# A change to a kernel

A Trainium2 kernel in raw Bass. Each change is traced through the code before it is run; then its result is given, and at the end why.

## The inputs

From the reference program:

~~~python
D_MODEL = 1024
BATCH = 1
SEQ = 256
DEPTH = 2
HEAD_DIM = 64
A_HEADS = 8
A_KV_HEADS = 2
A_GROUP = A_HEADS // A_KV_HEADS
A_WINDOW = 128
A_BLOCK = 128
A_BAND_BLOCKS = 3
B_HEADS = 8
GRID_W = 64
B_MAX_ROWS = 8
B_WIN_C = 16
B_QBLOCK_C = 16
B_KBAND_C = 32
FFN_HIDDEN = -(-8 * D_MODEL // (3 * 256)) * 256
ROPE_THETA = 10000.0
EPS = 1e-6
NEG = -1e30
A_Q_W = A_HEADS * HEAD_DIM
A_KV_W = A_KV_HEADS * HEAD_DIM
B_W = B_HEADS * HEAD_DIM
IN_WIDTHS = [A_Q_W, A_KV_W, A_KV_W, B_W, B_W, B_W, D_MODEL, D_MODEL]
IN_COLS = sum(IN_WIDTHS)
IN_SPLITS = np.cumsum(IN_WIDTHS)[:-1].tolist()
N_HEADS_A = 8
HEAD_DIM_A = 64
D_A = N_HEADS_A * HEAD_DIM_A
ATTN_PATTERNS = ((128, 1), (512, 4), (2048, 16))
ATTN_BLOCK = 128
NUM_BUCKETS = 32
MAX_DISTANCE = 2048
N_HEADS_M = 4
HEAD_DIM_M = 128
D_M = N_HEADS_M * HEAD_DIM_M
CONV_K = 4
MLSTM_CHUNK = 128
P_IN = 3 * D_A + 2 * D_M
D_FF = 2816
N_EXPERTS = 8
TOP_K = 2
D_FF_E = 3584
N_DENSE = (DEPTH + 1) // 2
N_MOE = DEPTH // 2
def setup_inputs(seed=0):
    out = dict(first_inputs(seed))
    for name, value in second_inputs(seed + 1).items():
        if name != "x":
            out[name + "_2"] = value
    return out
def setup_inputs(seed=0):
    import zlib
    import numpy as np
    out = dict(_drawn_inputs(seed))
    spreads = {}
    factors = {'attn_norm_g': 7.415,
     'q_norm_a': 8.0,
     'k_norm_a': 8.0,
     'sink_a': 8.0,
     'q_norm_b': 8.0,
     'k_norm_b': 8.0,
     'rel_bias_b': 2.836,
     'rel_bias_2': 3.507,
     'b_gate_2': 8.0,
     'conv_b_2': 8.0,
     'm_norm_g_2': 25.453,
     'router_b_2': 8.0}
    for name, (base, spread) in spreads.items():
        noise = np.random.default_rng([zlib.crc32(name.encode()), seed]).standard_normal(out[name].shape)
        drawn = base * np.exp(spread * noise) if base else spread * noise
        out[name] = __import__('jax').numpy.asarray(drawn.astype(out[name].dtype))
    for name, factor in factors.items():
        out[name] = (out[name] * factor).astype(out[name].dtype)
    return out
~~~

## The kernel

This version passes the check below. Parts that the changes do not touch are left out, as marked.

~~~python
import concourse.bass as bass
from concourse import mybir
from contextlib import ExitStack
import math
import numpy as np
NEG = -1e30
EPS = 1e-6
LN_EPS = 1e-5
ALPHA = 4.0 ** 0.25
NRAW = 3
NSET = 3
SLOT = 2048
# ... lines 13 to 63 left out
def slot_words(s):
    if s == "mlstm":
        return 8 * 128 + 4 * 128 + 96
    return sum((r1 - r0) * (c1 - c0) for _, _, r0, r1, c0, c1 in s)
# ... lines 68 to 116 left out
    def at(self, *key):
        return self.sem, self.value[key] if self.counted else self.value.get(key, 0)
    def now(self):
        return self.sem, self.n
class Groups:
    def __init__(self, banks, full, out):
        self.banks, self.full_sem, self.out_sem = banks, full, out
        self.number, self.at, self.uses, self.emptied = {}, 0, [0] * 8, []
    def again(self):
        self.at, self.uses = 0, [0] * 8
    def skip(self, n):
        self.at += n
    def take(self, engine, *key):
        b = self.at % 8
        self.at += 1
        self.number[key] = b, self.uses[b]
        if self.uses[b]:
            engine.wait_ge(self.out_sem[b], self.uses[b])
        self.uses[b] += 1
        return self.banks[b]
    def bank(self, *key):
        return self.banks[self.number[key][0]]
# ... lines 139 to 141 left out
        b, use = self.number[key]
# ... lines 143 to 147 left out
        b, use = self.number[key]
# ... lines 149 to 154 left out
    def wait_ge(self, sem, value):
        return self
# ... lines 157 to 159 left out
    def wait_ge(self, sem, value):
        if self.passed.get(id(sem), 0) < value:
            self.passed[id(sem)] = value
            self.q.wait_ge(sem, value)
# ... lines 164 to 168 left out
def first_slot(l, part):
    return BASE[l] + part
# ... lines 171 to 174 left out
class Stream:
    def __init__(self):
# ... lines 177 to 180 left out
        self.half = [sum(r1 - r0 for _, _, r0, r1, _, _ in s[:1]) // 2 if s != "mlstm" else 0 for s in plan]
        self.source, at = [], 0
# ... lines 183 to 194 left out
        self.place, self.before, self.turn = [], [], []
# ... lines 196 to 211 left out
def program(nc, x_d, pos_d, ws_d, vec_d, row_d, ln_d, rel_d, relb_d, rw_d, cst_d, one_d, lnc_d, out_d):
# ... lines 213 to 219 left out
    with ctx:
# ... lines 221 to 241 left out
        def at(name, offset, n, dt=f32):
            assert offset + n <= 22016
            return nc.alloc_sbuf_tensor_at(name, [128, n], dt, offset=arena_at + 4 * offset)
# ... lines 245 to 260 left out
        XH, XL = at("XH", 7168, 2048, f32r), at("XL", 9216, 2048, f32r)
# ... lines 262 to 269 left out
        banks = [ctx.enter_context(nc.psum_tensor(f"bank{i}", [128, 512], f32)) for i in range(8)]
# ... lines 271 to 284 left out
        both = [(n + str(t), c) for t in range(2) for n, c in
                (("ss", 2), ("ms", 1), ("rs", 1), ("st", 12), ("ag", 2), ("ve", 1), ("rv", 1))]
# ... lines 287 to 331 left out
        part = signal("part")
# ... lines 333 to 350 left out
        groups = Groups(banks, *([ctx.enter_context(nc.semaphore(f"s_{n}{i}")) for i in range(8)]
                                 for n in ("full", "out")))
# ... lines 353 to 355 left out
        T, A, V, G, S = (Engine(q) for q in (nc.tensor, nc.scalar, nc.vector, nc.gpsimd, nc.sync))
        def t_mm(o, l, r, start, stop):
            return T.q.matmul(o, l, r, start=start, stop=stop)
# ... lines 359 to 366 left out
        def t_turn_x(b, t):
            src = LB[0][:, 1024 * t:1024 * t + 1024] if b < 4 else XV[:, t, :]
            T.wait_ge(*ident_in.at())
            for c4 in range(2):
# ... lines 371 to 374 left out
                room = groups.take(T, "h", b, t, c4)
# ... lines 376 to 387 left out
        def t_first_products(s, b, n, keys, between, third):
            def ready(k, t):
                return out("h", b, t, k // 4)
            for t in range(2):
                room = groups.take(T, *keys[t])
# ... lines 393 to 401 left out
        def t_tokens(s, lhs, ready, n, keys):
            step_k = 8 if n <= 256 else 4
            rooms = {}
            for i, k0 in enumerate(range(0, 8, step_k)):
                for t, key in enumerate(keys):
                    if i == 0:
                        rooms[t] = groups.take(T, *key)
# ... lines 409 to 414 left out
        def t_features(s, kt, cols, width, sides, keys):
            w = weights(s, kt, cols, width)
            for side, key in zip(sides, keys):
                room = groups.take(T, *key)
# ... lines 419 to 427 left out
        def t_gate(l, j, parts=(0, 1)):
            s = gate_slot(l, j)
            w = weights(s, 8, 2, 128)
            room = groups.take(T, "gate", l, j) if 0 in parts else groups.bank("gate", l, j)
# ... lines 432 to 441 left out
        def t_mix(l):
# ... lines 443 to 447 left out
            for j in range(4):
                s = first_slot(l, MIX if l < 2 else BR) + j
                w = weights(s, 4, 2, 256)
                rooms = [groups.take(T, "mix", l, j, c) for c in range(2)]
# ... lines 452 to 463 left out
        def t_down(s, src, ready, kts, name, i, tiles, after_first=None, tail=None, between=()):
            rooms = {}
            def rows(t, s_, k, k0, halves=(0, 1)):
                w = weights(s_, 2, 1, 1024)
                for h in halves:
                    if k == 0:
                        rooms[t, h] = groups.take(T, name, i, t, h)
# ... lines 471 to 515 left out
        def t_swiglu(s, lhs, ready, chunks, tiles, i, between=(), first=None):
            left = []
            def turn():
                for c, t, n in left:
                    T.wait_ge(*out("gu", i, c, t))
                    room = groups.take(T, "tu", i, c, t)
# ... lines 522 to 526 left out
            for c, (c0, c1) in enumerate(chunks):
                n = c1 - c0
                if first and c == 0:
                    rooms = {}
                    def third(t, ready):
                        rooms[t] = groups.take(T, "gu", i, 0, t)
# ... lines 533 to 535 left out
                    t_first_products(s, 2 * i + 1, n, [("gg", i, 0, t) for t in range(2)], first, third)
# ... lines 537 to 550 left out
        def t_scores(l, a, t, q, k, n, ready):
            for h2 in range(4):
                room = groups.take(T, "sc", l, a, t, h2)
                h0 = 4 * (h2 // 2) + h2 % 2
                for i in range(2):
                    for mark in ready(h0 + 2 * i):
                        T.wait_ge(*mark)
                    ins = t_mm(room[:, 256 * i:256 * i + n], q(h0 + 2 * i, t), k(h0 + 2 * i)[:, 0:n], True, True)
                ins.then_inc(*groups.fill("sc", l, a, t, h2))
        def t_turn_p(l, a, t, heads, kts, done):
            blocks = [(h, i) for h in range(heads) for i in range(kts)]
            for c in range(0, len(blocks), 4):
                room = groups.take(T, "pt", l, a, t, c // 4)
# ... lines 564 to 568 left out
        def t_values(l, a, t, heads, kts, v, ready):
            per = 4
            for r in range(heads // per):
                room = groups.take(T, "pv", l, a, t, r)
                for h in range(per * r, per * r + per):
                    for i in range(kts):
# ... lines 575 to 578 left out
                        ins = t_mm(room[:, o:o + 128], PT[:, c:c + 128], v(h, i), i == 0, i == kts - 1)
                ins.then_inc(*groups.fill("pv", l, a, t, r))
        def t_turn_o(l, a, t, o, ready):
            room = groups.take(T, "to", l, a, t)
# ... lines 583 to 588 left out
        def t_fold(l, name, n, src, ready):
            for c2 in range(n // 256):
                room = groups.take(T, "fold", l, name, c2)
                for c in (2 * c2, 2 * c2 + 1):
# ... lines 593 to 597 left out
                ins.then_inc(*groups.fill("fold", l, name, c2))
        def t_flip(l, src, j, n, ready):
            T.wait_ge(*cst_in.at())
            T.wait_ge(*ready)
            for c in range(n // 512):
                room = groups.take(T, "flip", l, c)
                t_mm(room[:, :], j, src[:, 512 * c:512 * c + 512], True, True).then_inc(*groups.fill("flip", l, c))
        def t_normed(l):
            return lambda k, t: out("h", 2 * l, t, k // 4)
        def t_block_one(l):
            s = BASE[l]
            def kva(t, ready):
                room = groups.take(T, "kva", l, t)
# ... lines 611 to 613 left out
            if l == 0:
                room = groups.take(T, "table")
                T.wait_ge(*small_in.at())
                t_mm(room[0:8, 0:384], PT[0:32, 384:392], PT[0:32, 0:384], True, True).then_inc(*groups.fill("table"))
# ... lines 618 to 673 left out
        def t_feed_forward(l, s_hidden, s_down):
            turn = t_swiglu(s_hidden, HV, lambda k, t: out("h", 2 * l + 1, t, k // 4), F_CHUNKS, 2, l,
                            first=lambda: t_turn_x(2 * l + 1, 1))
            t_down(s_down, FV, lambda k, t: out("tu", l, k // 4, t), 22, "dn", l, 2, turn,
                   tail=lambda: t_turn_x(2 * l + 2, 0))
        def t_block_two(l):
# ... lines 680 to 719 left out
            def heads(name, w, src, ready):
                for h2 in range(2):
                    room = groups.take(T, name, l, h2)
                    for h in (2 * h2, 2 * h2 + 1):
                        T.wait_ge(*ready(h))
                        ins = t_mm(room[:, 256 * (h % 2):256 * (h % 2) + 256], w(h), src[:, 256 * h:256 * h + 256],
# ... lines 726 to 728 left out
            for t in range(2):
                room = groups.take(T, "mvt", l, t)
                for h in range(4):
                    ins = t_mm(room[:, 128 * h:128 * h + 128], XM[:, 256 * h + 128 * t:256 * h + 128 * t + 128],
# ... lines 733 to 736 left out
            room = groups.take(T, "if", l)
            n = 0
            for name, src in (("mv", VM), ("mq", QM), ("mk", KM)):
                for h in range(4):
                    T.wait_ge(*out(name, l, h // 2))
                    w = wif[:, 4 * ("mq", "mk", "mv").index(name) + h, :]
                    ins = t_mm(room[0:8, 0:256], w, src[:, 256 * h:256 * h + 256], n == 0, n == 11)
# ... lines 744 to 746 left out
            room = groups.take(T, "ift", l)
# ... lines 748 to 753 left out
            room = groups.take(T, "bc", l)
            T.wait_ge(*inputs.at(l))
            t_mm(room[:, 0:4], tri, FLV[:, 0, :], True, True)
            t_mm(room[:, 4:8], ones, FLV[:, 0, :], True, False)
            t_mm(room[:, 4:8], tri, FLV[:, 1, :], False, True).then_inc(*groups.fill("bc", l))
            T.wait_ge(*forgets.at(l))
            for h2 in range(2):
                room = groups.take(T, "rw", l, h2)
                for h in (2 * h2, 2 * h2 + 1):
                    o = 256 * (h % 2)
                    def col(v, t, c):
                        return v[:, t, c:c + 1].to_broadcast([128, 128])
                    t_mm(room[:, o:o + 128], col(IF, 0, h), ident, True, False)
                    t_mm(room[:, o:o + 128], col(FNV, 0, h), tri, False, True)
                    t_mm(room[:, o + 128:o + 256], col(IF, 1, h), ident, True, False)
                    t_mm(room[:, o + 128:o + 256], col(FNV, 0, h), ones, False, False)
                    ins = t_mm(room[:, o + 128:o + 256], col(FNV, 1, h), tri, False, True)
                ins.then_inc(*groups.fill("rw", l, h2))
            for t in range(2):
                n = 128 * (t + 1)
                for h2 in range(2):
                    room = groups.take(T, "ms", l, t, h2)
                    for h in (2 * h2, 2 * h2 + 1):
                        ins = t_mm(room[:, 256 * (h % 2):256 * (h % 2) + n],
                                   QM[:, 256 * h + 128 * t:256 * h + 128 * t + 128], KM[:, 256 * h:256 * h + n],
                                   True, True)
                    ins.then_inc(*groups.fill("ms", l, t, h2))
                t_gate(l, 5, (t,))
            for t in range(2):
                t_turn_o(l, "a", t, O, [out("pv", l, "c", t, r) for r in range(2)])
            for t in range(2):
                t_turn_p(l, "m", t, 4, t + 1, lambda l, a, t, h: out("ms", l, t, h // 2))
                t_gate(l, 6, (t,))
                t_values(l, "m", t, 4, t + 1, lambda h, i: VT[:, 512 * i + 128 * h:512 * i + 128 * h + 128],
                         lambda i: out("mvt", l, i))
            t_gate(l, 7)
            for t in range(2):
                t_turn_o(l, "m", t, O2, [onorm.at(l, t)])
            t_mix(l)
# ... lines 793 to 802 stand in the diff
                    T.wait_ge(*part.at("h", 7, t, k // 4))
                    t_mm(room[:, 0:16], HV[0][:, k, 128 * t:128 * t + 128], RWS[:, 16 * k:16 * k + 16], k == 0, False)
                for k in range(8):
                    T.wait_ge(*out("h", 7, t, k // 4))
                    ins = t_mm(room[:, 0:8], HV[1][:, k, 128 * t:128 * t + 128], RWS[:, 16 * k:16 * k + 8], False, k == 7)
                ins.then_inc(*groups.fill("rt", t))
            se = sm["se"]
            room = groups.take(T, "pos")
# ... lines 811 to 818 stand in the diff
            t_mm(room[:, 0:8], ones, se[:, 0:8], True, False)
            t_mm(room[:, 0:8], ones, se[:, 8:16], False, True).then_inc(*groups.fill("most"))
        def t_gather(p):
            def move(c2, v):
                room = groups.take(T, "ga", p, v, c2)
                for t in range(2):
                    T.wait_ge(*((tokens_in if v else part).at(*([t] if v else ["xs", t]))))
                    for i in range(2):
                        T.wait_ge(*selr.at(2 * p + i, t))
                for j in range(2):
                    for t in range(2):
                        a = 1024 * t + 256 * c2 + 128 * j
                        ins = t_mm(room[:, 256 * j:256 * j + 256], (XL if v else XH)[:, a:a + 128],
                                   SELR[:, 256 * t:256 * t + 256], t == 0, t == 1)
                ins.then_inc(*groups.fill("ga", p, v, c2))
            return [lambda c2=c2, v=v: move(c2, v) for c2 in range(4) for v in range(2)]
        def t_turn_sel(p):
            room = groups.take(T, "sel", p)
            for i in range(2):
                for t in range(2):
                    T.wait_ge(*select.at(2 * p + i, t))
                    a = 256 * i + 128 * t
                    ins = T.q.transpose(room[:, a:a + 128], SEL[:, a:a + 128], ident)
            ins.then_inc(*groups.fill("sel", p))
        def t_scatter(e, t):
            a = 256 * (e % 2) + 128 * t
            w = SELT[:, a:a + 128]
            T.wait_ge(*out("sel", e // 2))
            for h in range(2):
                room = groups.take(T, "sca", e, t, h)
# ... lines 849 to 860 stand in the diff
                if e % 2 == 0:
                    between += [lambda: t_turn_sel(e // 2)]
                elif e % 8 < 7:
                    later = t_gather(e // 2 + 1)
                    sixth = later[5]
                    def past():
                        groups.skip(2)
                        sixth()
                    later[5] = past
                turn = t_swiglu(expert_slot(e), GV[e % 2], lambda k, t: out("ga", e // 2, 1, k // 2),
# ... lines 871 to 878 stand in the diff
                t_mm(banks[7][:, :], PT[:, 1024:1152], PT[:, 1024:1536], True, True)
        def tensor_front():
            t_warm()
            t_turn_x(0, 0)
            for l in range(2):
                t_block_one(l)
# ... lines 885 to 891 stand in the diff
                a_at[0] += 1
                if not stream.split[n]:
                    continue
                half = stream.words[n] // 2
                A.wait_ge(landed[stream.place[n]], 16 * stream.turn[n])
                if c >= NSET:
                    A.wait_ge(*freed[c - NSET])
                for i in range(2):
                    A.q.activation(sets[c % NSET][0][:, half * i:half * i + half],
                                   raws[stream.place[n]][:, half * i:half * i + half],
                                   ACT.Copy).then_inc(*hi.mark(n, i))
        def a_copy(dst, key, n, scale=1.0):
            A.wait_ge(*full(*key))
            A.q.activation(dst, groups.bank(*key)[:, 0:n], ACT.Copy, scale=scale).then_inc(*groups.empty(*key))
        def a_part(dst, src, *key):
            A.wait_ge(*full(*key))
            A.q.activation(dst, src, ACT.Copy, scale=1.0).then_inc(*part.mark(*key))
        def a_turn_x(b, t):
            for c4 in range(2):
                a_part(HV[0][:, 4 * c4:4 * c4 + 4, 128 * t:128 * t + 128],
                       groups.bank("h", b, t, c4)[:, :].rearrange("p (c n) -> p c n", c=4), "h", b, t, c4)
        def a_turn_o(l, a, t, dst):
            a_part(dst[0][:, :, 128 * t:128 * t + 128],
                   groups.bank("to", l, a, t)[:, :].rearrange("p (c n) -> p c n", c=4), "to", l, a, t)
        def a_square(b, t):
            if b < 4:
                for h in range(2):
                    if b == 0:
# ... lines 920 to 934 left out
        def a_gate(l, j):
            room = groups.bank("gate", l, j)
# ... lines 937 to 962 left out
        def a_mix(l):
            s = first_slot(l, MIX if l < 2 else BR)
            for j in range(4):
                a_hi(s + j + 2)
                for f in (2 * j, 2 * j + 1):
                    A.wait_ge(*merged.at(l, f))
                    A.q.activation(MH[:, 256 * f:256 * f + 256], GT[:, 512 * f:512 * f + 256], ACT.Copy,
                                   scale=1.0).then_inc(*part.mark("mix", l, f))
# ... lines 971 to 998 left out
        def a_swiglu(s, chunks, tiles, i, dst, between=(), first=None):
            left = []
            def turn():
                for c, t, n, f in left:
                    a_part(dst[0][:, f:f + n // 128, 128 * t:128 * t + 128],
                           groups.bank("tu", i, c, t)[:, 0:n].rearrange("p (c k) -> p c k", k=128), "tu", i, c, t)
                left.clear()
            between = list(between)
            for c, (c0, c1) in enumerate(chunks):
                n = c1 - c0
                for a in range(2):
                    if first and c == 0 and a == 0:
                        a_hi(s + 2)
                        first()
# ... lines 1013 to 1016 left out
                    elif first and c == 0:
                        continue
                    else:
                        for _ in range(1 if n <= 256 else 2):
# ... lines 1021 to 1025 left out
                for t in range(tiles):
# ... lines 1027 to 1029 left out
                    A.q.activation(TT[t][:, 0:n], groups.bank("gg", i, c, t)[:, 0:n],
# ... lines 1031 to 1033 left out
        def a_feed_forward(l, s_hidden, s_down):
            turn = a_swiglu(s_hidden, F_CHUNKS, 2, l, FV, first=lambda: a_turn_x(2 * l + 1, 1))
# ... lines 1036 to 1106 left out
        def a_block_two(l):
# ... lines 1108 to 1124 left out
            for c in range(2):
                a_hi(s + Z2 + c + 2)
                A.wait_ge(*full("z", l, c))
                A.q.activation(ZT[:, 512 * c:512 * c + 512], groups.bank("z", l, c)[:, :], ACT.Tanh,
# ... lines 1129 to 1173 left out
            for t in range(2):
                A.wait_ge(*out("to", l, "m", t))
                A.q.activation(OB[0][:, :, 128 * t:128 * t + 128],
                               O2[:, 512 * t:512 * t + 512].rearrange("p (c n) -> p c n", c=4), ACT.Copy,
                               scale=1.0).then_inc(*part.mark("om", l, t))
            a_hi(s + BR + 2)
            a_mix(l)
            a_gain_load(2 * l + 1)
            a_down(s + OUT2, 4, 2 * l + 1)
            if l == 2:
                a_feed_forward(l, s + HID2, s + DOWN2)
        def a_router():
            def tokens(t):
                A.wait_ge(*normed.at(7, t, 1))
                A.q.activation(XH[:, 1024 * t:1024 * t + 1024], XV[:, t, :], ACT.Copy,
                               scale=1.0).then_inc(*part.mark("xs", t))
            tokens(0)
            a_turn_x(7, 1)
            tokens(1)
            A.wait_ge(*top.at(3, "c", 1))
            A.q.dma_start(BIAS[:, 0:2048], bass.AP(ln_d.tensor, 3 * 2048, [[0, 128], [1, 2048]])
                          ).then_inc(*ln_in.mark(8))
        def a_gates():
            for t in range(2):
                A.wait_ge(*gap.at(t))
                A.q.activation(sm[f"d{t}"], sm[f"d{t}"], ACT.Exp).then_inc(*gap_exp.mark(t))
        def a_gather(p):
            def move(c2, v):
                A.wait_ge(*full("ga", p, v, c2))
                A.q.activation((GL if v else GH)[:, :].rearrange("p (i c n) -> p c i n", i=2, c=8)[:, 2 * c2:2 * c2 + 2],
# ... lines 1204 to 1216 stand in the diff
                if e % 2 == 0:
                    between += [lambda: a_copy(SELT[:, :], ("sel", e // 2), 512)]
                elif e % 8 < 7:
                    later = a_gather(e // 2 + 1)
                turn = a_swiglu(expert_slot(e), E_CHUNKS, 1, ("e", e), EV, between)
                for j in range(14):
                    a_hi(expert_slot(e) + 28 + j + 2)
                    if j == 0:
                        turn()
                    if 3 <= j < 3 + len(later):
                        later[j - 3]()
                for h in range(2):
                    a_part(YH[:, 512 * h:512 * h + 512], groups.bank("dn", ("e", e), 0, h)[:, :], "dn", ("e", e), 0, h)
        def scalar_front():
            A.q.dma_start(GR, bass.AP(ln_d.tensor, 8192, [[0, 128], [1, 1024]])).then_inc(*g_first.mark(0))
            A.q.dma_start(CST[:, 0:128], cst_d[:, 0:128]).then_inc(*ident_in.mark())
            a_square(0, 0)
            a_hi(0)
            a_turn_x(0, 0)
            a_square(0, 1)
            a_hi(1)
            for l in range(2):
                a_block_one(l)
            A.wait_ge(*small_in.at())
            A.q.activation(RWV[:, :, 0, :], RW[:, :].rearrange("p (k n) -> p k n", k=8), ACT.Copy, scale=1.0).then_inc(*part.mark("rw"))
# ... lines 1242 to 1248 stand in the diff
                v_at[0] += 1
                if not stream.split[n]:
                    continue
                half = stream.words[n] // 2
                wh, wl = sets[c % NSET]
                raw = raws[stream.place[n]]
                for i in range(2):
                    V.wait_ge(*hi.at(n, i))
                    V.q.tensor_tensor(wl[:, half * i:half * i + half], raw[:, half * i:half * i + half],
                                      wh[:, half * i:half * i + half].bitcast(f32),
                                      ALU.subtract).then_inc(*lo.mark(n, i))
        def v_copy(dst, key, n, scale=None):
            V.wait_ge(*full(*key))
            if scale is None:
                V.q.tensor_copy(dst, groups.bank(*key)[:, 0:n]).then_inc(*groups.empty(*key))
            else:
                V.q.tensor_scalar(dst, groups.bank(*key)[:, 0:n], scale, None,
                                  ALU.mult).then_inc(*groups.empty(*key))
        def v_rest(dst, src, *key):
            V.wait_ge(*part.at(*key))
            V.q.tensor_tensor(dst[1], src, dst[0].bitcast(f32), ALU.subtract).then_inc(*groups.empty(*key))
        def v_turn_x(b, t):
            for c4 in range(2):
                v_rest([d[:, 4 * c4:4 * c4 + 4, 128 * t:128 * t + 128] for d in HV],
                       groups.bank("h", b, t, c4)[:, :].rearrange("p (c n) -> p c n", c=4), "h", b, t, c4)
        def v_turn_o(l, a, t, dst):
            v_rest([d[:, :, 128 * t:128 * t + 128] for d in dst],
                   groups.bank("to", l, a, t)[:, :].rearrange("p (c n) -> p c n", c=4), "to", l, a, t)
# ... lines 1277 to 1331 left out
        def v_add_x(name, l, t, h, scale):
# ... lines 1333 to 1342 left out
            V.q.scalar_tensor_tensor(o, groups.bank(name, l, t, h)[:, :], scale, o, ALU.mult,
# ... lines 1344 to 1357 left out
        def v_swiglu(s, chunks, tiles, i, dst, between=(), first=None):
            left = []
            def turn():
                for c, t, n, f in left:
                    v_rest([d[:, f:f + n // 128, 128 * t:128 * t + 128] for d in dst],
                           groups.bank("tu", i, c, t)[:, 0:n].rearrange("p (c k) -> p c k", k=128), "tu", i, c, t)
                left.clear()
            between = list(between)
            for c, (c0, c1) in enumerate(chunks):
                n = c1 - c0
                for a in range(2):
                    if first and c == 0 and a == 0:
                        v_lo(s + 2)
                        first()
# ... lines 1372 to 1375 left out
                    elif first and c == 0:
                        continue
                    else:
                        for _ in range(1 if n <= 256 else 2):
# ... lines 1380 to 1384 left out
                for t in range(tiles):
# ... lines 1386 to 1389 left out
                    V.q.tensor_tensor(TU[t][:, 0:n], TT[t][:, 0:n], groups.bank("gu", i, c, t)[:, 0:n],
# ... lines 1391 to 1393 left out
        def v_feed_forward(l, s_hidden, s_down):
            turn = v_swiglu(s_hidden, F_CHUNKS, 2, l, FV, first=lambda: v_turn_x(2 * l + 1, 1))
# ... lines 1396 to 1398 left out
        def v_rope_tables():
# ... lines 1400 to 1412 left out
            for _ in range(3):
# ... lines 1414 to 1475 left out
        def v_scores(l, a, t, n, bias, sinks=None):
            L = LB[t]
            mx, nm = (sm[f"{x}{a}{t}"] for x in ("mx", "nm"))
            for h2 in range(4):
                room = groups.bank("sc", l, a, t, h2)
# ... lines 1481 to 1505 left out
        def v_values(l, a, t, o, scale, ready):
            V.wait_ge(*ready)
            for r in range(2):
                room = groups.bank("pv", l, a, t, r)[:, :].rearrange("p (h c d) -> p h c d", h=4, c=2)
# ... lines 1510 to 1516 left out
                else:
                    own = groups.bank("pv", l, a, t, r)[:, :].rearrange("p (a x d) -> p a x d", a=2, x=4)[:, :, 0:4:3, :]
# ... lines 1519 to 1528 left out
        def v_mix(l):
            s = first_slot(l, MIX if l < 2 else BR)
            for j in range(4):
                v_lo(s + j + 2)
                for c in range(2):
# ... lines 1534 to 1537 left out
                    V.q.scalar_tensor_tensor(g, g, 1.0, groups.bank("mix", l, j, c)[:, :], ALU.add,
# ... lines 1539 to 1541 left out
                    V.wait_ge(*part.at("mix", l, f))
# ... lines 1543 to 1545 left out
        def v_block_one(l):
# ... lines 1547 to 1553 left out
            if l == 0:
                v_rope_tables()
                V.wait_ge(*full("table"))
                V.q.tensor_tensor(PT[0:8, 512:896], groups.bank("table")[0:8, 0:384], PT[0:8, 512:896],
# ... lines 1558 to 1574 left out
            for c in range(6):
                V.wait_ge(*full("flip", l, c))
                V.q.tensor_tensor(BIAS[:, 512 * c:512 * c + 512].rearrange("p (a k) -> p a k", k=64),
                                  groups.bank("flip", l, c)[:, :].rearrange("p (a k) -> p a k", k=64),
# ... lines 1579 to 1635 left out
        def v_block_two(l):
# ... lines 1637 to 1680 left out
            V.q.tensor_copy(IFT[0:8, :], groups.bank("if", l)[0:8, 0:256]).then_inc(*groups.empty("if", l))
            v_gate(l, 3)
            V.wait_ge(*full("ift", l))
            V.q.tensor_tensor(IF, groups.bank("ift", l)[:, 0:16].rearrange("p (t n) -> p t n", t=2),
# ... lines 1685 to 1694 left out
            V.q.tensor_copy(BC, groups.bank("bc", l)[:, 0:8]).then_inc(*groups.empty("bc", l))
            for t in range(2):
                n, L = 128 * (t + 1), LB[t]
                mx, nm, gd, nq, rq = (sm[f"{x}m{t}"] for x in ("mx", "nm", "gd", "nq", "rq"))
                for h in range(4):
                    V.wait_ge(*full("rw", l, h // 2))
                    ins = V.q.tensor_tensor_reduce(
                        L[:, 256 * h:256 * h + n], groups.bank("rw", l, h // 2)[:, 256 * (h % 2):256 * (h % 2) + n],
# ... lines 1703 to 1712 left out
                for h in range(4):
# ... lines 1714 to 1716 left out
                    ins = V.q.scalar_tensor_tensor(
                        L[:, 256 * h:256 * h + n], groups.bank("ms", l, t, h // 2)[:, o:o + n], 128 ** -0.5,
# ... lines 1719 to 1732 left out
            for t in range(2):
# ... lines 1734 to 1737 left out
                V.q.tensor_tensor(o.rearrange("p (h d) -> p h d", h=4),
                                  groups.bank("pv", l, "m", t, 0)[:, :].rearrange("p (h d) -> p h d", h=4),
# ... lines 1740 to 1760 left out
            for t in range(2):
# ... lines 1762 to 1764 left out
                for h in range(4):
                    ins = V.q.scalar_tensor_tensor(
                        o[:, 128 * h:128 * h + 128], groups.bank("to", l, "m", t)[:, 128 * h:128 * h + 128],
# ... lines 1768 to 1770 left out
            for t in range(2):
                o = O2[:, 512 * t:512 * t + 512]
                V.wait_ge(*part.at("om", l, t))
# ... lines 1774 to 1782 left out
        def v_chosen(t):
            logit, rank = sm[f"lo{t}"], sm[f"rk{t}"]
            room = groups.bank("rt", t)
            V.wait_ge(*full("rt", t))
            V.q.tensor_tensor(logit, room[:, 0:8], ROW[:, 288:296], ALU.add).then_inc(*step.mark())
            V.wait_ge(*step.now())
            V.q.tensor_tensor(logit, logit, room[:, 8:16], ALU.add).then_inc(*groups.empty("rt", t))
            V.wait_ge(*out("rt", t))
# ... lines 1791 to 1802 left out
        def v_tokens(t):
            V.wait_ge(*part.at("xs", t))
            V.q.tensor_tensor(XL[:, 1024 * t:1024 * t + 1024], XV[:, t, :],
                              XH[:, 1024 * t:1024 * t + 1024].bitcast(f32), ALU.subtract).then_inc(*tokens_in.mark(t))
        def v_router():
# ... lines 1808 to 1817 left out
            V.q.tensor_tensor(POS, groups.bank("pos")[:, 0:16], sm["se"], ALU.mult).then_inc(*groups.empty("pos"))
# ... lines 1819 to 1827 left out
        def v_gates():
# ... lines 1829 to 1835 left out
            V.q.tensor_reduce(most, groups.bank("most")[:, 0:8], AX.X, ALU.max).then_inc(*groups.empty("most"))
            V.wait_ge(*out("most"))
            V.q.tensor_scalar(FLAG[:, :], most, 128.0, None, ALU.is_gt).then_inc(*flag.mark())
        def v_gates_end():
            for t in range(2):
                d, a1 = (sm[f"{n}{t}"] for n in ("d", "a1"))
                V.wait_ge(*gap_exp.at(t))
                V.q.tensor_tensor(d, d, sm["se"][:, 8 * t:8 * t + 8], ALU.mult).then_inc(*step.mark())
                V.wait_ge(*step.now())
                V.q.tensor_reduce(a1, d, AX.X, ALU.add).then_inc(*step.mark())
                V.wait_ge(*step.now())
                V.q.reciprocal(a1, a1).then_inc(*step.mark())
                V.wait_ge(*step.now())
                V.q.tensor_scalar(GW[:, 8 * t:8 * t + 8], d, a1[:, 0:1], None, ALU.mult).then_inc(*gate_done.mark(t))
        def v_choose(e, mark):
            p = e // 2
            V.wait_ge(*out("pos"))
            if p:
                V.wait_ge(*(out("ga", p - 1, 1, 3) if mark is selr else out("sel", p - 1)))
            for t in range(2):
                if mark is selr:
                    dst = SELR[:, 256 * t + 128 * (e % 2):256 * t + 128 * (e % 2) + 128]
                else:
                    dst = SEL[:, 256 * (e % 2) + 128 * t:256 * (e % 2) + 128 * t + 128]
                V.q.tensor_scalar(dst, CST[:, C_ROW:C_ROW + 128], 128.0 * (e // 8) + 1.0,
                                  POS[:, 8 * t + e % 8:8 * t + e % 8 + 1], ALU.add, ALU.is_equal).then_inc(*mark.mark(e, t))
        def v_scatter(e, t):
            V.wait_ge(*gate_done.at(t))
            for h in range(2):
                o = XV[:, t, 512 * h:512 * h + 512]
                V.wait_ge(*full("sca", e, t, h))
# ... lines 1867 to 1879 stand in the diff
                if e == 0:
                    between += [lambda: None, v_gates_end]
                if e % 2 and e % 8 < 7:
                    between += [lambda x=x, m=m: v_choose(x, m) for m in (selr, select) for x in (e + 1, e + 2)]
                turn = v_swiglu(expert_slot(e), E_CHUNKS, 1, ("e", e), EV, between)
                for j in range(14):
                    v_lo(expert_slot(e) + 28 + j + 2)
                    if j == 0:
                        turn()
# ... lines 1889 to 1896 stand in the diff
            v_norm(0, 0, lambda h: V.wait_ge(*x_in[0].at()))
            v_lo(0)
            v_turn_x(0, 0)
            v_norm(0, 1, lambda h: V.wait_ge(*x_in[1].at()))
            v_lo(1)
            for l in range(2):
                v_block_one(l)
            V.wait_ge(*part.at("rw"))
            V.q.tensor_tensor(RWV[:, :, 1, :], RW[:, :].rearrange("p (k n) -> p k n", k=8),
                              RWV[:, :, 0, :].bitcast(f32), ALU.subtract).then_inc(*router_split.mark())
# ... lines 1907 to 1913 stand in the diff
                for h in range(2):
                    V.wait_ge(*out("sca", 15, t, h))
        def vector_tail():
            for t in range(2):
                v_layer_norm(8, t, BIAS, lambda h: V.wait_ge(*out("sca", 7, t, h)))
        def g_power(o, x):
            G.wait_ge(*power.at())
            return G.q.tensor_tensor(o, x, PW[:, 0:x.shape[1]], ALU.pow)
        def g_norm(b):
            for t in range(2):
                G.wait_ge(*mean.at(b, t))
                o, x = ("rs", "ms") if b < 4 else ("rv", "ve")
                g_power(sm[f"{o}{t}"], sm[f"{x}{t}"]).then_inc(*root.mark(b, t))
        def g_turns(l):
            for j in range(2):
                G.wait_ge(*trig.at(j))
            G.wait_ge(*small_in.at())
            for t in range(2):
                for w in range(2):
                    g = ROW[:, 128 * l + 64 * w:128 * l + 64 * w + 64]
                    base = 256 * t + 128 * w
                    for hf in range(2):
                        a = base + 32 * hf
                        G.q.tensor_tensor(CS[:, a:a + 32], TRIG[:, 128 + 32 * t:160 + 32 * t],
                                          g[:, 32 * hf:32 * hf + 32], ALU.mult)
                        a = base + 64 + 32 * hf
                        ins = G.q.tensor_tensor(CS[:, a:a + 32], TRIG[:, 64 + 32 * t:96 + 32 * t],
                                                g[:, 32 - 32 * hf:64 - 32 * hf], ALU.mult)
# ... lines 1942 to 1988 left out
        def s_slot(n):
# ... lines 1990 to 2004 left out
            elif r.startswith("spare"):
                S.wait_ge(*full("rt", 1))
# ... lines 2007 to 2030 left out
                        for t in range(2):
                            for h in range(2):
                                S.wait_ge(*out("dn", 0, t, h))
                    for i in range(2):
                        S.q.dma_start(QT[64 * i:64 * i + 64, 0:3072].rearrange("p (h k) -> p h k", h=48),
                                      bass.AP(relb_d.tensor, (2 * l + i) * 48 * 127, [[1, 64], [127, 48], [1, 64]])
                                      ).then_inc(*bias_in.mark(l))
                if n == BASE[2] + 5:
                    S.wait_ge(*scr_out.at())
                    for t in range(2):
                        for h in range(2):
                            S.wait_ge(*out("dn", 1, t, h))
                    S.q.dma_start(GT[:, 0:2048].rearrange("p (h k) -> p h k", h=8),
                                  bass.AP(scr.tensor, 0, [[1, 128], [384, 8], [1, 256]])).then_inc(*bias_in.mark(2))
        def sync_rest():
            for n in range(expert_slot(8), expert_slot(16)):
                s_slot(n)
        def sync_tail():
            for t in range(2):
                for h in range(2):
                    S.wait_ge(*normed.at(8, t, h))
                    S.q.dma_start(out_d[0, 128 * t:128 * t + 128, 512 * h:512 * h + 512],
                                  XV[:, t, 512 * h:512 * h + 512]).then_inc(*final_out.mark())
            S.wait_ge(*final_out.now())
            S.wait_ge(*scr_out.at())
        def front():
            until[0] = expert_slot(8) - 1
            tensor_front()
            scalar_front()
# ... lines 2060 to 2065 stand in the diff
            a_experts(1)
            vector_rest()
            sync_rest()
        def tail():
            vector_tail()
            g_norm(8)
# ... lines 2072 to 2077 stand in the diff
        for x in signals:
            x.counted, x.n = True, 0
        groups.again()
        a_at[0], v_at[0] = 0, 0
        engines = (T, A, V, G, S)
        for e in engines:
            e.q, e.passed = e.queue, {}
        front()
# ... lines 2086 to 2091 stand in the diff
        for e, passed in zip(engines, before):
            e.passed = passed
        tail()
def kernel(**inputs):
    import numpy as _np
    import concourse.bacc as _bacc
    from concourse import mybir as _mybir
    from concourse.bass_utils import run_bass_kernel_spmd as _run
    I = {k: _np.asarray(v) for k, v in inputs.items()}
    def tiles(w):
        return w.reshape(w.shape[0] // 128, 128, w.shape[1]).transpose(1, 0, 2)
    def lay(s, l):
        if s != "mlstm":
            return _np.stack([tiles(I[n][idx][128 * r0:128 * r1, c0:c1]) for n, idx, r0, r1, c0, c1 in s], axis=2)
        return _np.concatenate([I["w_qk_m_2"][l].reshape(8, 128, 128).transpose(1, 0, 2).reshape(128, -1),
                                I["w_v_m_2"][l].transpose(1, 0, 2).reshape(128, -1),
                                tiles(I["w_if_2"][l]).reshape(128, -1)], axis=1)
    ws = _np.concatenate([lay(s, l).ravel() for f in (layer_one_slots, layer_two_slots) for l in range(2)
                          for s in f(l)])
    def cols(a):
        return a.reshape(-1, 128).T
    twice = lambda a: _np.concatenate([a, a])
    vec = _np.ascontiguousarray(_np.concatenate(
        [cols(I[n]) for n in ("b_gate_2", "conv_w_2", "conv_b_2", "m_norm_g_2")]
        + [_np.stack([twice(I[n][l]) for l in range(2) for n in ("q_norm_b", "k_norm_b")], axis=1)], axis=1))
    row = _np.concatenate([I["q_norm_a"][0], I["k_norm_a"][0], I["q_norm_a"][1], I["k_norm_a"][1],
                           I["sink_a"].ravel(), I["b_if_2"].ravel(), I["router_b_2"].ravel()])
    ln = _np.concatenate([_np.stack([I["ln_g_2"], I["ln_b_2"]], axis=2).ravel(),
# ... lines 2120 to 2138 left out
~~~

## The check

Each version is built for the chip and then run in the instruction-level simulator with its race detector on. The run must end, and the outputs must be finite and agree with the reference within bounds. A version can fail by a data race, a semaphore race, a deadlock, NaN or inf, wrong values, a read of memory that it has not written, or a refusal by the build. The simulator fills memory that was never written with NaN and refuses most reads of bytes that still belong to an earlier tile. The race detector takes semaphore waits and drains, with what follows from them, as order. Queue order serves between TensorE's matmuls and transposes, except in the row-tile case below; on another engine it does not order a compute instruction's write after an earlier compute instruction's read, whatever the distance. It also counts as data races, when nothing orders them, two engines on one PSUM bank and 32-partition quadrant, reads included; two matmuls from different row tiles of one tiling mode into one bank and quadrant; and two Pool instructions in which different Q7 cores both read or both write the same 16 partitions, the cores being counted from each operand's start partition. A wait on an engine's compute instruction covers its earlier compute instructions. Most reads of SBUF or PSUM bytes last written under another tensor's name are refused, padding included.

## Change 1, to the kernel above

~~~diff
--- before.py
+++ after.py
@@ -793,10 +793,16 @@
             t_down(s + OUT2, MV, lambda k, t: mixed.at(l, k), 8, "wo", l, 2, tail=lambda: t_turn_x(2 * l + 1, 0))
             if l == 2:
                 t_feed_forward(l, s + HID2, s + DOWN2)
+        def t_idle(room, n):
+            T.wait_ge(*part.at("xs", 0))
+            for _ in range(n):
+                t_mm(room[:, 128:512], XH[:, 0:128], XH[:, 0:384], True, True)
         def t_router():
             for t in range(2):
                 if t == 1:
+                    t_idle(room, 12)
                     t_turn_x(7, 1)
+                    t_idle(room, 2)
                 room = groups.take(T, "rt", t)
                 T.wait_ge(*router_split.at())
                 for k in range(8):
@@ -811,8 +817,10 @@
             T.wait_ge(*chosen.at(0))
             t_mm(room[:, 0:8], tri, se[:, 0:8], True, True)
             t_mm(room[:, 8:16], ones, se[:, 0:8], True, False)
+            t_idle(groups.bank("rt", 0), 7)
             T.wait_ge(*chosen.at(1))
             t_mm(room[:, 8:16], tri, se[:, 8:16], False, True).then_inc(*groups.fill("pos"))
+            t_idle(groups.bank("rt", 0), 4)
         def t_most():
             se = sm["se"]
             room = groups.take(T, "most")
@@ -849,12 +857,13 @@
                 T.wait_ge(*out("dn", ("e", e), 0, h))
                 t_mm(room[:, :], w, YH[:, 512 * h:512 * h + 512], True, False)
                 t_mm(room[:, :], w, YL[:, 512 * h:512 * h + 512], False, True).then_inc(*groups.fill("sca", e, t, h))
-        def t_experts(page):
-            for go in t_gather(4 * page):
-                go()
-            if page == 0:
+        def t_experts(page, first=0, last=8):
+            if first == 0:
+                for go in t_gather(4 * page):
+                    go()
+            if page == 0 and first == 0:
                 t_most()
-            for e in range(8 * page, 8 * page + 8):
+            for e in range(8 * page + first, 8 * page + last):
                 between, later = [], []
                 if e % 8:
                     between += [lambda t=t: t_scatter(e - 1, t) for t in range(2)]
@@ -871,8 +880,9 @@
                                 E_CHUNKS, 1, ("e", e), between)
                 t_down(expert_slot(e) + 28, EV, lambda k, t: out("tu", ("e", e), k // 4, 0), 28, "dn", ("e", e), 1, turn,
                        between=later)
-            for t in range(2):
-                t_scatter(8 * page + 7, t)
+            if last == 8:
+                for t in range(2):
+                    t_scatter(8 * page + 7, t)
         def t_warm():
             T.wait_ge(*zeroed.at())
             for _ in range(5):
@@ -885,7 +895,7 @@
             for l in (2, 3):
                 t_block_two(l)
             t_router()
-            t_experts(0)
+            t_experts(0, last=7)
         def a_hi(s):
             while a_at[0] <= min(s, until[0]):
                 n, c = a_at[0], stream.number[a_at[0]]
@@ -1204,13 +1214,14 @@
                                groups.bank("ga", p, v, c2)[:, :].rearrange("p (c i n) -> p c i n", c=2, i=2), ACT.Copy,
                                scale=1.0).then_inc(*groups.empty("ga", p, v, c2))
             return [lambda c2=c2, v=v: move(c2, v) for c2 in range(4) for v in range(2)]
-        def a_experts(page):
-            for go in a_gather(4 * page):
-                go()
-            if page == 0:
+        def a_experts(page, first=0, last=8):
+            if first == 0:
+                for go in a_gather(4 * page):
+                    go()
+            if page == 0 and first == 0:
                 a_hi(expert_slot(0) + 2)
                 a_gates()
-            for e in range(8 * page, 8 * page + 8):
+            for e in range(8 * page + first, 8 * page + last):
                 between, later = [], []
                 if e % 8:
                     between += [lambda: None] * 2
@@ -1242,7 +1253,7 @@
             for l in (2, 3):
                 a_block_two(l)
             a_router()
-            a_experts(0)
+            a_experts(0, last=7)
         def v_lo(s):
             while v_at[0] <= min(s, until[0]):
                 n, c = v_at[0], stream.number[v_at[0]]
@@ -1867,13 +1878,13 @@
                 V.wait_ge(*(out("sca", e - 1, t, h) if e else scaled.at("dn", 3)))
                 V.q.scalar_tensor_tensor(o, groups.bank("sca", e, t, h)[:, :], GW[:, 8 * t + e % 8:8 * t + e % 8 + 1],
                                          o, ALU.mult, ALU.add).then_inc(*groups.empty("sca", e, t, h))
-        def v_experts(page):
-            if page:
+        def v_experts(page, first=0, last=8):
+            if page and first == 0:
                 for e in (8, 9):
                     v_choose(e, selr)
                 for e in (8, 9):
                     v_choose(e, select)
-            for e in range(8 * page, 8 * page + 8):
+            for e in range(8 * page + first, 8 * page + last):
                 between = []
                 if e % 8:
                     between += [lambda t=t, e=e: v_scatter(e - 1, t) for t in range(2)]
@@ -1889,8 +1900,9 @@
                 for h in range(2):
                     v_rest([d[:, 512 * h:512 * h + 512] for d in (YH, YL)], groups.bank("dn", ("e", e), 0, h)[:, :],
                            "dn", ("e", e), 0, h)
-            for t in range(2):
-                v_scatter(8 * page + 7, t)
+            if last == 8:
+                for t in range(2):
+                    v_scatter(8 * page + 7, t)
         def vector_front():
             V.q.memset(PT[:, 1024:1536], 0.0).then_inc(*zeroed.mark())
             V.q.memset(PW, -0.5).then_inc(*power.mark())
@@ -1907,7 +1919,7 @@
             for l in (2, 3):
                 v_block_two(l)
             v_router()
-            v_experts(0)
+            v_experts(0, last=7)
         def vector_rest():
             v_experts(1)
             for t in range(2):
@@ -2060,6 +2072,10 @@
             vector_front()
             pool_front()
             sync_front()
+        def last_expert():
+            t_experts(0, first=7)
+            a_experts(0, first=7)
+            v_experts(0, first=7)
         def rest():
             until[0] = expert_slot(16) - 1
             t_experts(1)
@@ -2072,6 +2088,7 @@
             sync_tail()
         a_at, v_at = [0], [0]
         front()
+        last_expert()
         rest()
         tail()
         assert sorted(groups.emptied) == sorted(groups.number.values())
@@ -2086,6 +2103,7 @@
         for e in engines:
             e.wait_ge(*flag.at())
         heavy = nc.values_load(FLAG[0:1, 0:1], min_val=0, max_val=1)
+        last_expert()
         before = [dict(e.passed) for e in engines]
         with nc.If(heavy):
             rest()
~~~

### Trace

1. The diff, hunk by hunk.
 - New `t_idle(room, n)`: waits `part.at("xs", 0)`, then n matmuls into `room[:, 128:512]` from `XH[:, 0:128]` and `XH[:, 0:384]`, with no increment.
 - `t_router`, t == 1: `t_idle(room, 12)` before `t_turn_x(7, 1)` and `t_idle(room, 2)` after it. They touch one PSUM bank.
 - "pos" part: 7 idles on `groups.bank("rt", 0)` after `chosen.at(0)`, and 4 after the "pos" fill.
 - `t_experts`, `a_experts`, `v_experts`: `first`/`last` parameters; the gather, `t_most`, `a_gates` and the choose of 8 and 9 run only at first == 0; the final scatter only at last == 8.
 - The fronts stop at `last=7`; new `last_expert()` runs expert 7 on T, A, V.
 - Planning pass: front, last_expert, rest, tail. Emission: last_expert after `values_load` and before `before` and the `If`.

2. Operands of `t_idle`. The output is 384 fp32 columns at 128, bytes 512 to 2047 of a 2 KiB bank: one bank. The stationary operand is 128 columns and the moving one 384, both f32r in SBUF, as in `t_gather`, which also reads `XH` in f32r. Who writes the bytes first? `tokens(0)` writes `XH[:, 0:1024]` and marks `("xs", 0)`, and `t_idle` waits for that. The read covers 0:384, inside it, under the same name. The read is closed.

3. Does the wait hang? `tokens(0)` on A waits only `normed.at(7, t, 1)` with t = 0, the norm of token tile 0. It stands before `a_turn_x(7, 1)`, and nothing in it needs T's later turn of tile 1. No cycle appears.

4. Which bank is `room` at t == 1? In trip t = 0, `room = groups.take(T, "rt", t)` gives the bank of `("rt", 0)`. It is filled by 8 matmuls on `room[:, 0:16]` and 8 on `room[:, 0:8]`, the last with `ins.then_inc(*groups.fill("rt", t))`. The name is not reassigned until the take for t = 1 after both idles, as `t_turn_x` has its own local `room`. So all 14 idles go to the bank of `("rt", 0)`, all four quadrants.

5. Do the idles spoil the logits' values? Each has start True, which by the Trainium skill's PSUM page clears the written bits of the whole bank and not its data. The rt 0 sums are complete by then, so columns 0:16 keep their values. No wrong values arise this way.

6. Who reads that bank? `v_chosen(0)`: `V.wait_ge(*full("rt", t))`, then `V.q.tensor_tensor(logit, room[:, 0:8], ROW[:, 288:296], ALU.add)`, and after `step.now()` the second add on `room[:, 8:16]` with `groups.empty("rt", t)`. Vector reads of all 128 partitions in the same bank. The columns are disjoint from 128:512, but the check counts bank and quadrant, and the Trainium skill's PSUM page says disjoint columns of one bank × quadrant still collide.

7. Does anything order these reads before the 12 idles? T's waits after the rt 0 fill and before the idles: only `part.at("xs", 0)`. That comes from A, which waited for normed 7, tile 0. `v_chosen(0)` itself needs the rt 0 fill, which stands just ahead on T's queue. T does not wait `out("rt", 0)` or `chosen.at(0)` there. The read-before-idle order is absent for the first twelve.

8. Could the reads be ordered after the idles instead? `full("rt", 0)` is incremented before them, so that wait does not cover them. The body of `v_router` (1808 to 1817) is left out, so the place of `v_chosen(0)` among V's work is taken case by case.
 - `v_chosen(0)` ahead of `v_turn_x(7, 1)`: V has no shown wait on a T instruction later than the rt 0 fill. The 12 idles and the reads are unordered.
 - `v_chosen(0)` after `v_turn_x(7, 1)`: its `v_rest` waits `part.at("h", 7, 1, c4)`, marked by A after the full of that turn, and T issued that turn after the 12 idles. A wait on an engine's compute instruction covers its earlier compute instructions, so the 12 come before the reads. The 2 idles are issued after the turn's last fill, so the turn does not cover them. Does T hold them for the reads? Their only explicit wait is "xs" 0, and `t_turn_x` needs V's norm, which in this case precedes the turn.

9. In the second case, what would cover the two? A V wait on `full("rt", 1)` or later on T ahead of `v_chosen(0)` would. The shown wait on `full("rt", 1)` is in `v_chosen(1)`. T's "pos" part waits `chosen.at(0)` and then `chosen.at(1)`, which points to tile 0 first. So under either placement one idle group meets the Vector reads without order; only an unseen wait could remove it.

10. The later idles: the 7 stand after `chosen.at(0)`. `v_chosen(0)` has `V.wait_ge(*out("rt", t))` after its reads, and the chosen mark should follow, so the reads of that bank are over. The 4 follow `chosen.at(1)`. The bank's index is passed by takes h, h, rt 1, pos, and rt 0's number does not come round within these four takes. These close.

11. The expert split. T: front runs e = 0 to 6, whose e = 6 trip queues scatter of 5; e = 7 queues `t_scatter(e - 1, t)` of 6, and with last == 8 scatter of 7 follows. A and V are cut the same way. Neither e = 7 nor the cut moves takes: T's take order is unchanged, and both passes have front, last_expert, rest.

12. Flag: `v_gates` marks it from `full("most")`, which page 0 does at first == 0, before expert 7 needs it. All engines wait it before the load. Sync's stream of expert 7 raws needs T, A and V to go on, and these pass the flag with no more of it than its first two slots, so no printed wait closes a cycle. `before` is taken after last_expert, so the snapshot includes its waits on both paths.

13. Weighing: the split looks sound. The idle matmuls in the rt 0 bank run beside Vector's reads of that bank with no order between them, in one group or the other, on either placement of `v_chosen(0)`. A report of a PSUM bank conflict is to be expected; the doubt is the unprinted `v_router`.

Verdict before the run: it fails with a data race (chance of passing: 12 in 100).

### Result

The version failed with a data race.

~~~text
PsumBankConflict: PSUM bank conflict (core 0): DVE READ(bank5) and the earlier PE WRITE(bank5) both use PSUM bank 5, partitions 0-31, and nothing orders them: the earlier instruction is PE instruction #7610 and engine DVE is only synchronized with PE instructions through #7588.
Prior Instruction I-8777 :  PE Matmult out=[dt.float32@bank5_set+128:[[512, 128], [1, 384]]] in=[dt.float32r@XH_72_set:[[2048, 128], [1, 384]], dt.float32r@XH_72_set:[[2048, 128], [1, 128]]] start_tensor_calc=True stop_tensor_calc=True tile_size=(128, 128) tile_position=(0, 0) 
Current Instruction I-19023 : DVE TensorTensor wait:S[s_full5]>=60 out=[dt.float32@SM_set+264:[[544, 128], [1, 8]]] in=[dt.float32@bank5_set:[[512, 128], [1, 8]], dt.float32@ROW_set+288:[[296, 128], [1, 8]]] op=AluOpType.add  update:S[s_step]++1
~~~

## Why change 1 failed

Another version passed the same check. Against the failing version:

~~~diff
--- before.py
+++ after.py
@@ -799,11 +799,11 @@
                 t_mm(room[:, 128:512], XH[:, 0:128], XH[:, 0:384], True, True)
         def t_router():
             for t in range(2):
+                room = groups.take(T, "rt", t)
                 if t == 1:
                     t_idle(room, 12)
                     t_turn_x(7, 1)
                     t_idle(room, 2)
-                room = groups.take(T, "rt", t)
                 T.wait_ge(*router_split.at())
                 for k in range(8):
                     T.wait_ge(*part.at("h", 7, t, k // 4))
@@ -814,13 +814,14 @@
                 ins.then_inc(*groups.fill("rt", t))
             se = sm["se"]
             room = groups.take(T, "pos")
+            first = groups.take(T, "ga", 0, 0, 0)
             T.wait_ge(*chosen.at(0))
             t_mm(room[:, 0:8], tri, se[:, 0:8], True, True)
             t_mm(room[:, 8:16], ones, se[:, 0:8], True, False)
-            t_idle(groups.bank("rt", 0), 7)
+            t_idle(first, 5)
             T.wait_ge(*chosen.at(1))
             t_mm(room[:, 8:16], tri, se[:, 8:16], False, True).then_inc(*groups.fill("pos"))
-            t_idle(groups.bank("rt", 0), 4)
+            t_idle(first, 5)
         def t_most():
             se = sm["se"]
             room = groups.take(T, "most")
@@ -828,7 +829,7 @@
             t_mm(room[:, 0:8], ones, se[:, 8:16], False, True).then_inc(*groups.fill("most"))
         def t_gather(p):
             def move(c2, v):
-                room = groups.take(T, "ga", p, v, c2)
+                room = groups.take(T, "ga", p, v, c2) if p + c2 + v else groups.bank("ga", 0, 0, 0)
                 for t in range(2):
                     T.wait_ge(*((tokens_in if v else part).at(*([t] if v else ["xs", t]))))
                     for i in range(2):
~~~

In trip t = 1, `t_idle(room, 12)` and `t_idle(room, 2)` run before `room = groups.take(T, "rt", t)`, so `room` is still the bank of `("rt", 0)`. That group's full increment has already been given, and `v_chosen(0)` may read it: `V.q.tensor_tensor(logit, room[:, 0:8], ROW[:, 288:296], ALU.add)`. The named DVE instruction has this shape, with `wait:S[s_full5]>=60`.

DVE is ordered only through PE #7588, likely the rt 0 fill. Twelve idles, eight transposes for the turn (their lines are left out) and two idles make 22, so #7610 is likely the second idle of the pair. No printed wait makes PE await those reads first.

The deciding rule is the check's, seen in the message: two engines on one bank and quadrant need order, even with columns 128:512 against 0:8.

Hunk 1 takes the bank of `("rt", 1)` before the idles. Its reader waits for the fill issued after them, and these idles leave rt 0's bank alone, so this pair is cured; hunk 2 moves the later idles off that bank too. On the chip an overlap would be an error too: the Trainium skill's PSUM page measures a TensorE write beside a VectorE read of one bank × quadrant as `PSUM_COLLISION` with wrong read data, disjoint columns included. No chip run is shown here.

The trace in hindsight. The forecast was right. Steps 4 to 7 decided it: stale `room`, rt 0's bank, reads that nothing orders. Step 9's "one idle group meets the Vector reads" is false, as is step 13's "in one group or the other": with DVE synchronized only through #7588, both groups, 14 matmuls, are unordered with the read. That also fits step 8's first case, a read not held behind the turn, so the doubt about `v_router` closes, likely. Step 8 rested on its left-out body, and step 10's "the chosen mark should follow" on left-out lines of `v_chosen`. The passing version keeps the expert split, which settles steps 11 and 12 for the simulator.

To carry over. When filler matmuls are put into a PSUM bank, check which group the bank variable names at that point and whether that group's full mark has already let another engine read the bank; disjoint columns do not help.
